# A change to a kernel

A Trainium2 kernel in raw Bass. Each change is traced through the code before it is run; then its result is given, and at the end why.

## The inputs

From the reference program:

~~~python
D_MODEL = 1024
BATCH = 1
SEQ = 128
DEPTH = 2
DEC_BATCH = 1
DEC_SEQ = 256
PAST_LEN = 128
GRID_W = 64
D_FOURIER = 256
N_FOURIER_GROUPS = 4
FOURIER_GROUP_DIM = D_FOURIER // N_FOURIER_GROUPS
NA_HEADS = 8
NA_HEAD_DIM = 64
D_NA = NA_HEADS * NA_HEAD_DIM
NA_MAX_ROWS = 8
NA_COLS = 16
NA_COL_BLOCK = 16
NA_BAND = 32
POOL_WINDOWS = (2, 4, 8, 16)
N_POOL_GROUPS = 4
D_POOL = 256
POOL_GROUP_DIM = D_POOL // N_POOL_GROUPS
D_IN = D_FOURIER + 3 * D_NA + D_POOL
IN_SPLITS = (D_FOURIER, D_FOURIER + D_NA, D_FOURIER + 2 * D_NA, D_FOURIER + 3 * D_NA)
N_BRANCHES = 3
PEER_HEADS = 8
PEER_N_KEYS = 128
PEER_N_EXPERTS = PEER_N_KEYS * PEER_N_KEYS
PEER_D_KEY = 256
PEER_TOPK = 16
TOKEN_BLOCK = 128
DENSE_BLOCK_THRESHOLD = 2048
EPS = 1e-6
NEG_INF = -1e30
kernel_name = "hybrid_dit_fnet_natten_pool_peer_step"
_drawn_inputs = setup_inputs
def setup_inputs(seed: int = 0) -> dict:
    key = jax.random.key(seed)
    ks = jax.random.split(key, 32)
    def nrm(k, shape, scale):
        return jax.random.normal(k, shape, jnp.float32) * scale
    return {
        "x_prompt": nrm(ks[0], (BATCH, SEQ, D_MODEL), 1.0),
        "x_sample": nrm(ks[1], (DEC_BATCH, DEC_SEQ, D_MODEL), 1.0),
        "cache_k": nrm(ks[2], (DEC_BATCH, DEPTH, NA_HEADS, PAST_LEN, NA_HEAD_DIM), 1.0),
        "cache_v": nrm(ks[3], (DEC_BATCH, DEPTH, NA_HEADS, PAST_LEN, NA_HEAD_DIM), 1.0),
        "c": nrm(ks[4], (DEC_BATCH, D_MODEL), 1.0),
        "c_ctx": nrm(ks[5], (D_MODEL,), 1.0),
        "w_ada": nrm(ks[6], (DEPTH, D_MODEL, 6 * D_MODEL), D_MODEL ** -0.5),
        "b_ada": nrm(ks[7], (DEPTH, 6 * D_MODEL), 0.02),
        "g_attn": 1.0 + nrm(ks[8], (DEPTH, D_MODEL), 0.02),
        "g_ffn": 1.0 + nrm(ks[9], (DEPTH, D_MODEL), 0.02),
        "w_in": nrm(ks[10], (DEPTH, D_MODEL, D_IN), D_MODEL ** -0.5),
        "w_fourier": nrm(ks[11], (DEPTH, D_FOURIER, D_MODEL), D_FOURIER ** -0.5),
        "w_pool_grp": nrm(ks[12], (DEPTH, N_POOL_GROUPS, POOL_GROUP_DIM, POOL_GROUP_DIM), POOL_GROUP_DIM ** -0.5),
        "pool_scale": 1.0 + nrm(ks[13], (DEPTH, D_POOL), 0.02),
        "w_pool": nrm(ks[14], (DEPTH, D_POOL, D_MODEL), D_POOL ** -0.5),
        "rel_bias": nrm(ks[15], (DEPTH, NA_HEADS, 2 * NA_MAX_ROWS - 1, 2 * NA_COLS - 1), 0.1),
        "w_attn": nrm(ks[16], (DEPTH, D_NA, D_MODEL), D_NA ** -0.5),
        "w_gate": nrm(ks[17], (DEPTH, D_MODEL, N_BRANCHES * D_MODEL), D_MODEL ** -0.5),
        "b_gate": nrm(ks[18], (DEPTH, N_BRANCHES * D_MODEL), 0.02),
        "w_out": nrm(ks[19], (DEPTH, D_MODEL, D_MODEL), D_MODEL ** -0.5),
        "peer_wq": nrm(ks[20], (DEPTH, D_MODEL, PEER_HEADS * PEER_D_KEY), D_MODEL ** -0.5),
        "peer_keys": nrm(ks[21], (DEPTH, PEER_HEADS, 2, PEER_N_KEYS, PEER_D_KEY // 2), (PEER_D_KEY // 2) ** -0.5),
        "peer_u": nrm(ks[22], (DEPTH, PEER_N_EXPERTS, D_MODEL), D_MODEL ** -0.5),
        "peer_v": nrm(ks[23], (DEPTH, PEER_N_EXPERTS, D_MODEL), PEER_HEADS ** -0.5),
        "g_final": 1.0 + nrm(ks[24], (D_MODEL,), 0.02),
    }
def setup_inputs(seed=0):
    import zlib
    import numpy as np
    out = dict(_drawn_inputs(seed))
    spreads = {}
    factors = {'pool_scale': 3.218, 'rel_bias': 4.103, 'b_gate': 4.513, 'g_final': 7.979, 'g_ffn': 3.432}
    for name, (base, spread) in spreads.items():
        noise = np.random.default_rng([zlib.crc32(name.encode()), seed]).standard_normal(out[name].shape)
        drawn = base * np.exp(spread * noise) if base else spread * noise
        out[name] = __import__('jax').numpy.asarray(drawn.astype(out[name].dtype))
    for name, factor in factors.items():
        out[name] = (out[name] * factor).astype(out[name].dtype)
    return out
~~~

## The kernel

This version passes the check below. Parts that the changes do not touch are left out, as marked.

~~~python
from contextlib import ExitStack
import concourse.bass as bass
from concourse import mybir
from concourse.alu_op_type import AluOpType as ALU
F32 = mybir.dt.float32
F32R = mybir.dt.float32r
U32 = mybir.dt.uint32
ACT = mybir.ActivationFunctionType
AX = mybir.AxisListType.X
P = 128
D = 1024
DEPTH = 2
TB = 3
T = TB * P
KC = D // P
HEADS = 8
DH = 64
GRID = 64
RB = 15 * 31
KEYS = 128
# ... lines 21 to 25 left out
UW = 1024
HB = 512
QB = 256
SLOTS = 4
U_IN = 0
U_GF = U_IN + 2 * KC
U_WF = U_GF + KC
U_GP = U_WF + 2
# ... lines 34 to 36 left out
U_OUT = U_WA + 4
U_Q = U_OUT + KC
U_PEER = U_Q + 2 * KC
UNITS = U_PEER
PAIRS = UNITS // 2
assert UNITS % SLOTS == 0
EUNITS = 2 * KEYS
EPAIRS = EUNITS // 2
ORDER = [("u", 0), ("u", 1)] + [x for n in range(2, KEYS) for x in (("u", n), ("v", n - 2))] + [("v", KEYS - 2), ("v", KEYS - 1)]
UAT = {n: i for i, (kind, n) in enumerate(ORDER) if kind == "u"}
VAT = {n: i for i, (kind, n) in enumerate(ORDER) if kind == "v"}
TE = T - P
PICKS = HEADS * TOPK
GBUF = 4
# ... lines 51 to 57 stand in the diff
BESIDE_P = {U_GF + 1: ("z", 0), U_GF + 2: ("z", 1), U_GF + 3: ("f", 0), U_GF + 4: ("z", 2), U_GF + 5: ("p", 0), U_GF + 6: ("d", 0),
            U_GF + 7: ("s", 0), U_GP: ("s", 1), U_GP + 2: ("y", 0), U_GP + 4: ("t", 0), U_GP + 6: ("t", 1), U_GA: ("v", 0)}
ADA_AT = {}
for _p, _u in ((2, U_IN + KC), (3, U_GF), (4, U_GP)):
    for _k in range(KC):
        ADA_AT[_u + _k] = (_p, _k)
TURN_PARTS = 5
for _k in range(TURN_PARTS, KC):
    ADA_AT[U_Q + 4 + _k - TURN_PARTS] = (5, _k)
ADA_ORDER = [ADA_AT[_u] for _u in sorted(ADA_AT) if _u < U_OUT] + [(5, _k) for _k in range(KC)]
TURN_LOADS = {U_OUT: (0, 1), U_OUT + 2: (2, 3), U_OUT + 4: (4,)}
MODS_AT = {U_GF + 3: ("ada", 2), U_GF + 6: ("gate", 0), U_GP + 3: ("ada", 3), U_GA + 3: ("ada", 4)}
# ... lines 70 to 76 left out
for _i in range(len(BESIDE), 2 * (U_WA - U_GF)):
# ... lines 78 to 83 left out
UBUF, VBUF = 5, 8
AHEAD = 5
V_IN_STAGE = {1: 0, 3: 1}
AFTER_SAMPLES = {u: UNITS - SLOTS + u for u in range(SLOTS)}
GT = 16
BY_POOL = (0, 3)
BY_DVE = 1
BY_ACT = 2
GN = 8
GGROUPS = KEYS // GN
# ... lines 94 to 100 stand in the diff
assert len(STAGE_UNIT) == NSTG
def _bank_tables():
    acc_use, acc_free, n, freed = {}, [], 0, {"v": 0, "a": 0}
    def modulated(m, parts):
        nonlocal n
        for p in parts:
            acc_use["ada", m, p] = n
# ... lines 108 to 138 left out
    for l in range(DEPTH):
        for k in range(KC):
            small("v", ("hs", l, k))
        for u in range(U_GF, U_OUT):
# ... lines 143 to 145 left out
            small("v", *[("bs", l) + x for i in (0, 1) for x in BESIDE[2 * (u - U_GF) + i]])
# ... lines 147 to 156 left out
        def stage(u):
            if u in STAGE_AT:
                small("a", *[("g", l, 4 * STAGE_AT[u] + n) for n in range(4)])
        for u in range(U_GF, U_OUT):
# ... lines 161 to 167 left out
        for u in range(U_OUT + 1, U_Q + 1):
            stage(u)
        small("a", *[("h2p", l, g) for g in range(2)])
        for u in range(U_Q + 1, U_Q + KC):
            stage(u)
        small("a", *[("h2a", l, g) for g in range(2)])
        for u in range(U_Q + KC, U_PEER):
            stage(u)
            if u in QUERY_P:
                small("a", (QUERY_P[u][0], l, QUERY_P[u][1]))
        small("a", ("qp", l, 2), ("qp", l, 3), ("sp", l, 2), ("sp", l, 3))
# ... lines 179 to 182 left out
def build(nc, a, o):
    with ExitStack() as ctx:
# ... lines 185 to 200 left out
        raw = sb("raw", [P, SLOTS, UW])
        whi = sb("whi", [P, SLOTS, UW], F32R)
        wlo = sb("wlo", [P, SLOTS, UW], F32R)
# ... lines 204 to 212 left out
        BIAS = part(2048, 4096, r=("p (b h n) -> p b h n", dict(b=2, h=HEADS)))
# ... lines 214 to 219 left out
        S = part(8192, 768, r=("p (s n) -> p s n", dict(s=2)))
# ... lines 221 to 293 left out
        UROWS = part(B0 + 1024, UBUF * D, r=("p (b n) -> p b n", dict(b=UBUF)))
# ... lines 295 to 297 left out
        GATEA = sb("gatea", [P, PICKS])
# ... lines 299 to 302 left out
        mask = sb("mask", [P, GRID])
# ... lines 304 to 327 left out
        bias_rows = nc.dram_tensor("bias_rows", (DEPTH * HEADS, GRID, RB), F32, kind="Internal").ap()
        toeplitz = nc.dram_tensor("toeplitz", (DEPTH, GRID, HEADS, 7 * GRID), F32, kind="Internal").ap()
        acc_done = sem("acc_done")
        acc_free = {"v": sem("acc_free_dve"), "a": sem("acc_free_act")}
        aux_done = sem("aux_done")
# ... lines 333 to 341 left out
        ada_landed = [sem(f"ada_landed{i}") for i in range(SLOTS)]
# ... lines 343 to 351 left out
        raw_landed = [sem(f"raw_landed{i}") for i in range(SLOTS)]
# ... lines 353 to 383 left out
        topp_ready = sem("topp_ready")
        expp_ready = sem("expp_ready")
        rowid_ready = sem("rowid_ready")
        urow_landed = [sem(f"urow_landed{i}") for i in range(UBUF)]
# ... lines 388 to 399 left out
        att_landed = sem("att_landed")
# ... lines 401 to 437 left out
        expert_hi = sem("expert_hi")
        u_split = sem("u_split")
        v_split = sem("v_split")
# ... lines 441 to 456 left out
        def _(sp):
            def modulation(n):
                v = a["w_ada"][bass.ds(n, 1)].rearrange("o (k p) n -> p (o k) n", p=P)
                for i in range(EARLY * KC):
                    p, k = i // KC, i % KC
                    if i >= SLOTS:
                        sp.wait_ge(ada_used, n * (EARLY * KC) + i + 1 - SLOTS)
                    elif n:
                        sp.wait_ge(raw_used, n * UNITS - SLOTS + i + 1)
                    sp.dma_start(raw[:, i % SLOTS, :], v[:, k, p * D:(p + 1) * D]).then_inc(ada_landed[i % SLOTS], 16)
            def layer(l, last):
                def weights(w, n0, i0=0):
                    v = w[bass.ds(l, 1)].rearrange("o (k s p) n -> p (o k) s n", p=P, s=2)
                    return lambda i: v[:, i + i0, :, n0:n0 + UW]
# ... lines 471 to 475 left out
                def prompt_units(u0, u1, w, n0):
                    v = w[bass.ds(l, 1)].rearrange("o (k p) n -> p (o k) n", p=P)
                    for i, u in enumerate(range(u0, u1)):
                        if u in AFTER_SAMPLES:
                            wait_lo(sp, l, AFTER_SAMPLES[u])
                        else:
                            sp.wait_ge(raw_used, l * UNITS + u + 1 - SLOTS)
                        sp.dma_start(raw[:, u % SLOTS, :], v[:, i, n0:n0 + UW]).then_inc(raw_landed[u % SLOTS], 16)
                        if u - STORE_BEHIND in STAGE_AT:
                            store_stage(STAGE_AT[u - STORE_BEHIND])
                def pairs(u0, u1, source):
                    for i, u in enumerate(range(u0, u1, 2)):
                        if u >= SLOTS:
                            wait_lo(sp, l, u - 3)
                        elif l:
                            sp.wait_ge(u_split, l * KEYS)
                            sp.wait_ge(v_split, l * KEYS)
                        else:
                            sp.wait_ge(ada_used, EARLY * KC - 2 + u)
                        for s in (0, 1):
                            if u - 2 + s in ADA_AT:
                                part_of_modulation(*ADA_AT[u - 2 + s])
                        for k in TURN_LOADS.get(u, ()):
                            part_of_modulation(5, k)
                        sp.dma_start(raw[:, u % SLOTS:u % SLOTS + 2, :], source(i)).then_inc(pair_landed[u // 2 % 2], 16)
                def part_of_modulation(p, k):
# ... lines 502 to 506 left out
                    v = a["w_ada"][bass.ds(l, 1)].rearrange("o (k p) n -> p (o k) n", p=P)
                    sp.dma_start(ADA[:, i % ADA_SLOTS, :], v[:, k, p * D:(p + 1) * D]).then_inc(part_landed[i % ADA_SLOTS], 16)
                pairs(U_IN, U_IN + 4, weights(a["w_in"], 0))
                if l == 0:
                    sp.wait_ge(bias_rows_stored, 16)
                    for n in range(DEPTH):
                        for h in range(HEADS):
                            src = bass.AP(tensor=bias_rows.tensor, offset=(n * HEADS + h) * GRID * RB + 4 * 31 + 15,
                                          ap=[[RB - 1, GRID], [31, 7], [1, GRID]])
                            sp.dma_start(toeplitz[n, :, h, :].rearrange("q (r k) -> q r k", r=7), src).then_inc(toeplitz_stored, 16)
                pairs(U_IN + 4, U_IN + 8, weights(a["w_in"], 0, 2))
                pairs(U_IN + 8, U_IN + 12, weights(a["w_in"], UW))
                sp.wait_ge(layer_free, l + 1)
                sp.wait_ge(toeplitz_stored, 16 * DEPTH * HEADS)
# ... lines 521 to 541 stand in the diff
                sp.wait_ge(gtb_free, l * 2 + 1)
                sp.dma_start(GTB, a["b_gate"][bass.ds(l, 1), 2:3, :].to_broadcast([P, NB, D])).then_inc(bgate_landed, 16)
                pairs(U_GP + 4, U_WP, weights(a["w_gate"], 2 * UW, 2))
                pairs(U_WP, U_GA, weights(a["w_pool"], 0))
                pairs(U_GA, U_GA + 4, weights(a["w_gate"], UW))
                sp.wait_ge(gtb_free, l * 2 + 2)
                sp.dma_start(GTB, a["b_gate"][bass.ds(l, 1), 1:2, :].to_broadcast([P, NB, D])).then_inc(bgate_landed, 16)
                pairs(U_GA + 4, U_WA, weights(a["w_gate"], UW, 2))
                pairs(U_WA, U_OUT, weights(a["w_attn"], 0))
                sp.wait_ge(rows_stored, l * 32 + 16)
                sp.wait_ge(att_done, l + 1)
                sp.dma_start(GATE1, gate_rows[bass.ds(l, 1), 0, 1, :].to_broadcast([P, D])).then_inc(gate1_landed, 16)
                pairs(U_OUT, U_Q, weights(a["w_out"], 0))
                pairs(U_Q, U_Q + 4, weights(a["peer_wq"], 0))
                sp.wait_ge(out_done, l + 1)
                sp.dma_start(KEYT, a["keys"][bass.ds(l, 1)].rearrange("o p h n -> (o p) h n")).then_inc(keys_landed, 16)
                pairs(U_Q + 4, U_Q + 8, weights(a["peer_wq"], 0, 2))
                pairs(U_Q + 8, U_PEER, weights(a["peer_wq"], UW))
                store_gates(1)
                prompt_units(U_IN, U_IN + 8, a["w_in"], 0)
                for t, src in ((dft_p, "dft_p"), (pool_p, "pool_p")):
                    sp.dma_start(t, a[src]).then_inc(pconst_landed, 16)
                for g in range(2):
                    sp.dma_start(GTBP[:, g, :], a["b_gate"][bass.ds(l, 1), 2 * g, :].to_broadcast([P, D])).then_inc(bgate_landed_p, 16)
                sp.dma_start(GATE1P, gate_rows[bass.ds(l, 1), 0, 0, :].to_broadcast([P, D])).then_inc(gate1p_landed, 16)
                prompt_units(U_IN + 8, U_GF, a["w_in"], UW)
                prompt_units(U_GF, U_WF, a["w_gate"], 0)
                sp.wait_ge(zp_ready, l * 4 + 4)
                for n0, out in ((768, o["new_k"]), (1280, o["new_v"])):
                    sp.dma_start(out[bass.ds(l, 1)].rearrange("o h t d -> (o t) h d"),
                                 ZP[:, n0:n0 + 512].rearrange("p (h d) -> p h d", h=HEADS)).then_inc(kv_stored, 16)
                prompt_units(U_WF, U_GP, a["w_fourier"], 0)
                prompt_units(U_GP, U_WP, a["w_gate"], 2 * UW)
                sp.wait_ge(gtbp_free, l + 1)
                sp.dma_start(GTBP[:, 0, :], a["b_gate"][bass.ds(l, 1), 1, :].to_broadcast([P, D])).then_inc(bgate_landed_p, 16)
                prompt_units(U_WP, U_GA, a["w_pool"], 0)
                prompt_units(U_GA, U_WA, a["w_gate"], UW)
                prompt_units(U_WA, U_OUT, a["w_attn"], 0)
                sp.wait_ge(att_done_p, l + 1)
                sp.dma_start(KEYTP, a["keys"][bass.ds(l, 1)].rearrange("o p h n -> (o p) h n")).then_inc(keysp_landed, 16)
                prompt_units(U_OUT, U_Q, a["w_out"], 0)
                prompt_units(U_Q, U_Q + 8, a["peer_wq"], 0)
                prompt_units(U_Q + 8, U_PEER, a["peer_wq"], UW)
                def group(g, s, used):
                    if used is not None:
                        sp.wait_ge(w_ready, l * KEYS + used)
                    sp.dma_start(GCH[:, s].rearrange("p t n -> p (t n)"),
                                 gmat[bass.ds(g, 1)].rearrange("o p n -> (o p) n")).then_inc(group_landed[s], 16)
                def expert_pair(q, half):
                    sp.dma_start(raw[:, 2 * half:2 * half + 2, :].rearrange("p s n -> p (s n)"),
                                 a["experts"][bass.ds(q, 1)].rearrange("o p n -> (o p) n")).then_inc(expert_landed[half], 16)
                if not last:
# ... lines 594 to 597 left out
                for q in range(2):
                    if last:
# ... lines 600 to 603 left out
                if last:
# ... lines 605 to 611 left out
                for q in range(2, 4):
                    sp.wait_ge(u_split, l * KEYS + q)
                    if q > 2:
                        sp.wait_ge(v_split, l * KEYS + q - 2)
# ... lines 616 to 618 left out
                sp.dma_start(GATE2, gate_rows[bass.ds(l, 1), 1, 1, :].to_broadcast([P, D])).then_inc(gate2_landed, 16)
                sp.dma_start(GATE2P, gate_rows[bass.ds(l, 1), 1, 0, :].to_broadcast([P, D])).then_inc(gate2p_landed, 16)
                if last:
                    sp.dma_start(GFIN, a["g_final"].to_broadcast([P, D])).then_inc(gfin_landed, 16)
                for q in range(4, EPAIRS):
                    sp.wait_ge(u_split, l * KEYS + q)
                    sp.wait_ge(v_split, l * KEYS + q - 2)
# ... lines 626 to 640 left out
        def _(pool):
# ... lines 642 to 653 left out
            def lo(value, slot):
                pool.wait_ge(hi_ready, value)
                pool.tensor_tensor(wlo[:, slot], raw[:, slot], whi[:, slot].bitcast(F32), ALU.subtract).then_inc(lo_ready, 1)
            def gather_u(l, j):
                if l * PICKS + j >= UBUF:
                    pool.wait_ge(urow_used, l * PICKS + j - UBUF + 1)
                pool.indirect_dma_start(UROWS[:, j % UBUF, :], None, a["u_rows"],
                                        bass.IndirectOffsetOnAxis(ap=ROWID[:, j:j + 1], axis=0))\
                    .then_inc(urow_landed[j % UBUF], 16)
            def gather_v(l, j):
                if j >= VBUF:
                    pool.wait_ge(vrow_used, l * PICKS + j - VBUF + 1)
                pool.indirect_dma_start(VROWS[:, j % VBUF, :], None, a["v_rows"],
                                        bass.IndirectOffsetOnAxis(ap=ROWID[:, j:j + 1], axis=0))\
                    .then_inc(vrow_landed[j % VBUF], 16)
            def layer(l):
                lo(l * UNITS + 1, 0)
                root(2 * l)
                for s in range(1, SLOTS):
                    lo(l * UNITS + s + 1, s)
                with pool.Fori(1, U_GF // SLOTS) as i:
                    for s in range(SLOTS):
                        lo(l * UNITS + i * SLOTS + s + 1, s)
                if l:
                    root_prompt(2 * l)
                with pool.Fori(U_GF // SLOTS, (U_Q + 4) // SLOTS) as i:
                    for s in range(SLOTS):
                        lo(l * UNITS + i * SLOTS + s + 1, s)
                root(2 * l + 1)
                with pool.Fori(0, (UNITS - U_Q - 4) // SLOTS) as i:
                    for s in range(SLOTS):
                        lo(l * UNITS + i * SLOTS + U_Q + 4 + s + 1, s)
# ... lines 686 to 699 left out
                for i in range(NSTG):
                    for n in BY_POOL:
                        if i:
                            pool.wait_ge(aux_done, AUX_USE["g", l, 4 * (i - 1) + n] + 1)
                        for j in range(4 * n, 4 * n + 4):
                            t = i * GT + j
                            x = pool.tensor_scalar(HOT2[:, j, :], iota[:], SELT[:, 1, t:t + 1], None, ALU.is_equal)
                        x.then_inc(hot2_ready, 1)
# ... lines 708 to 715 stand in the diff
                        s = V_IN_STAGE[n]
# ... lines 717 to 722 stand in the diff
                pool.tensor_tensor(spare[:], eps[:], eps[:], ALU.add)
                pool.drain()
                pool.tensor_tensor(spare[:], eps[:], nhalf[:], ALU.pow)
            root_prompt(0)
            for l in range(DEPTH):
                layer(l)
# ... lines 729 to 731 left out
        def _(act):
            def columns(n):
                for t, src in ((bada, "bada"), (gcol, "gcol")):
                    act.dma_start(t[:], a[src][bass.ds(n, 1)].rearrange("o p s k -> (o p) s k")).then_inc(cols_landed, 16)
                act.dma_start(pscale[:], a["pool_scale"][bass.ds(n, 1)].rearrange("o p s -> (o p) s")).then_inc(cols_landed, 16)
                for g in range(4):
                    act.dma_start(wpg[64 * (g % 2):64 * (g % 2) + 64, g // 2, 64 * (g % 2):64 * (g % 2) + 64],
                                  a["w_pool_grp"][bass.ds(n, 1), g].rearrange("o c e -> (o c) e")).then_inc(cols_landed, 16)
# ... lines 740 to 763 left out
            def layer(l, last):
# ... lines 765 to 779 left out
                def hi(u, l=l):
                    q = u // 2
                    act.wait_ge(pair_landed[q % 2], l * (8 * PAIRS) + 16 * (q // 2 + 1))
                    if u >= SLOTS:
                        act.wait_ge(unit_used, l * UNITS + u + 1 - SLOTS)
# ... lines 785 to 787 left out
                    act.activation(whi[:, u % SLOTS], raw[:, u % SLOTS], ACT.Copy).then_inc(hi_ready, 1)
                for u in range(U_IN + 1 if l else U_IN, U_GF + 2):
                    hi(u)
                    if u == U_IN + KC + 2:
                        passed("s", "in0", z(0), (0,))
                    if u == U_IN + KC + 3:
                        passed("s", "in0", z(0), (1,))
                    if u == U_IN + KC + 6 and l:
                        squares_prompt(2 * l)
                def exps(i):
# ... lines 798 to 800 left out
                    act.activation(PR[:, i % 2], S[:, i % 2], ACT.Exp, bias=nmax[:, i % 2:i % 2 + 1],
# ... lines 802 to 807 left out
                for u in range(U_GF, U_OUT):
                    i = 2 * (u - U_GF)
                    hi(u + 2)
                    if u == U_GF:
# ... lines 812 to 817 left out
                    if u in (U_WF, U_WP):
                        modulation(l, 3 + (U_WF, U_WP).index(u))
                    if u in (U_WF, U_WP, U_WA):
                        sigmoid((U_WF, U_WP, U_WA).index(u))
                for u in range(U_OUT + 2, U_Q + KC + 2):
                    if u == U_Q + 4:
                        squares(2 * l + 1)
                    hi(u)
                hi(U_Q + KC + 2)
# ... lines 827 to 838 left out
                hi(U_Q + KC + 3)
                hi(U_Q + KC + 4)
                queries(0)
                hi(U_Q + KC + 5)
                hi(U_Q + KC + 6)
                scores(0, 0)
                hi(U_Q + KC + 7)
# ... lines 846 to 876 left out
                def exps_prompt(g):
                    act.wait_ge(s_ready_p, l * 2 + g + 1)
                    v = SP[:, g]
                    act.activation(v, v, ACT.Exp).then_inc(p_ready_p, 1)
# ... lines 881 to 884 left out
                def exps_top(t):
                    act.wait_ge(top_ready, l * NB + t + 1)
                    act.activation(SEL[:, t, 2], SEL[:, t, 2], ACT.Exp).then_inc(exp_ready, 1)
# ... lines 888 to 897 left out
                def stage(u):
                    i = STAGE_AT[u]
                    s = i % 2
                    if i >= 2:
                        act.wait_ge(stage_stored[s], l * (8 * NSTG) + 16 * (i // 2))
                    for n in range(4):
                        use = AUX_USE["g", l, 4 * i + n]
                        act.wait_ge(aux_done, use + 1)
                        act.activation(STG[s][:, :, 4 * n:4 * n + 4, :].rearrange("p g t n -> p t g n"),
                                       aux[use % 2][:].rearrange("p (t g n) -> p t g n", t=4, n=GN), ACT.Copy)\
                           .then_inc(aux_free["a"], 1)
                    act.drain().then_inc(stage_ready, 1)
                    if i + 1 < NSTG:
                        hot_act(i + 1)
                columns_prompt("hp", 0)
                passed("p", "in0", zp(0))
                act.drain().then_inc(zp_ready, 2)
                passed("p", "in1", zp(D))
                act.drain().then_inc(zp_ready, 2)
                small_prompt("z", 0, small_ready_p)
                small_prompt("z", 1, small_ready_p)
                small_prompt("f", 0, small_ready_p)
                small_prompt("z", 2, small_ready_p)
# ... lines 921 to 931 stand in the diff
                sigmoid_prompt(1)
                stage(U_GA)
                small_prompt("v", 0, att_done_p)
                stage(U_GA + 2)
                stage(U_GA + 4)
                stage(U_GA + 6)
                stage(U_WA)
# ... lines 939 to 948 left out
                stage(U_Q)
                columns_prompt("h2p", 1)
                stage(U_Q + 2)
                stage(U_Q + 5)
# ... lines 953 to 957 left out
                stage(U_Q + 8)
                def queries_prompt(j):
                    evacuated(PQTP[:, 4 * j:4 * j + 4, :].rearrange("p k t -> p (k t)"), ("qp", l, j), HB)
                    if j % 2:
                        act.drain().then_inc(pqtp_ready, 1)
                def scores_prompt(j):
                    evacuated(ZP[:, j * HB:(j + 1) * HB], ("sp", l, j), HB)
                    if j % 2:
# ... lines 966 to 975 stand in the diff
                    queries_prompt(j)
                for j in range(2, 4):
                    scores_prompt(j)
                if not last:
# ... lines 980 to 992 stand in the diff
                        act.wait_ge(w_ready, l * KEYS + n - 1)
                    act.activation(ACTB[:, n % 2], aux[n % 2][:, 0:TS], ACT.Gelu_apprx_tanh).then_inc(act_ready, 1)
                    if 1 <= n < KEYS - 2:
                        expert_hi_of(UAT[n + 2])
                    elif n == KEYS - 2:
                        expert_hi_of(VAT[KEYS - 2])
# ... lines 999 to 1002 left out
                    if 1 <= n < KEYS - 2:
                        if n >= 2:
                            act.wait_ge(v_done, l * KEYS + n - 1)
                        expert_hi_of(VAT[n])
                    elif n == KEYS - 2:
                        act.wait_ge(v_done, l * KEYS + KEYS - 3)
                        expert_hi_of(VAT[KEYS - 1])
# ... lines 1010 to 1012 left out
                    act.activation(COEF[:, n:n + 1], GELU[:, n:n + 1], ACT.Copy, scale=GATEA[:, n:n + 1]).then_inc(coef_ready, 1)
                if not last:
                    hi(U_IN, l + 1)
                squares(2 * l + 2)
                if last:
# ... lines 1018 to 1025 left out
            act.dma_start(bias_rows, rb.rearrange("n (o c) -> n o c", o=1).to_broadcast([DEPTH * HEADS, GRID, RB]))\
# ... lines 1027 to 1034 left out
        def _(pe):
# ... lines 1036 to 1064 left out
            def modulation(n):
                for p in range(EARLY):
                    for k in range(KC):
                        i = p * KC + k
                        pe.wait_ge(ada_landed[i % SLOTS], n * (16 * EARLY * KC // SLOTS) + 16 * (i // SLOTS + 1))
                        conditioned(n, p, k, raw[:, i % SLOTS, :], ada_used)
# ... lines 1071 to 1073 left out
            def layer(l, last):
                def prompt_unit(u, x, use, first, last):
                    pe.wait_ge(raw_landed[u % SLOTS], l * (16 * UNITS // SLOTS) + 16 * (u // SLOTS + 1))
                    s = u % SLOTS
                    for h in range(2):
                        if first:
                            open_acc(use + h)
                        mm = pe.matmul(accum(use + h)[:], x, raw[:, s, h * HB:(h + 1) * HB], start=first, stop=last)
                        if last:
                            mm.then_inc(acc_done, 1)
                    (pe.drain() if last else mm).then_inc(raw_used, 1)
                def unit(u, lt, chunk, use, first, last, beside=None):
                    wait_lo(pe, l, u)
                    s = u % SLOTS
                    for h in range(2):
                        if beside and h:
                            beside()
                        for t in range(NB):
# ... lines 1092 to 1094 left out
                            for n, (x, w) in enumerate(((lh, whi), (lh, wlo), (ll, whi))):
                                mm = pe.matmul(accum(use + NB * h + t)[:], x, w[:, s, h * HB:(h + 1) * HB],
                                               start=first and n == 0, stop=last and n == 2)
                            if last:
                                mm.then_inc(acc_done, 1)
                    (pe.drain() if last else mm).then_inc(unit_used, 1)
# ... lines 1101 to 1114 left out
                def stage(u):
                    i = STAGE_AT[u]
                    for n in range(4):
                        b = bank("g", l, 4 * i + n)
                        if n == 0:
                            pe.wait_ge(hot1_ready, l * NSTG + i + 1)
                        if n == BY_ACT:
                            pe.wait_ge(hot3_ready, l * NSTG + i + 1)
                        if n in BY_POOL:
                            pe.wait_ge(hot2_ready, (l * NSTG + i) * len(BY_POOL) + BY_POOL.index(n) + 1)
                        for j in range(4):
                            mm = pe.matmul(b[:, j * P:(j + 1) * P], HOT1[:, i % 2, 4 * n + j, :], HOT2[:, 4 * n + j, :], start=True, stop=True)
                        mm.then_inc(aux_done, 1)
# ... lines 1128 to 1205 left out
                turned_pass("hs", XN, xn(1), U_IN, ACC_USE["s", l, "in0"], 0)
# ... lines 1207 to 1210 left out
                for k in range(KC):
                    unit(U_IN + KC + k, (LTh, LTl), k, ACC_USE["s", l, "in1"], k == 0, k == KC - 1)
                def small(kind, i):
# ... lines 1214 to 1224 left out
                    if (kind, i) == ("s", 0):
                        pe.wait_ge(qk_ready, l + 1)
                        pe.wait_ge(att_landed, l * (16 * 6) + 16 * 6)
# ... lines 1228 to 1263 left out
                for name, lt, c0 in (("gf", (LTh, LTl), 0), ("wf", (BTh, BTl), 0), ("gp", (LTh, LTl), 0), ("wp", (BTh, BTl), 6),
                                     ("ga", (LTh, LTl), 0), ("wa", (BTh, BTl), 2)):
                    u0, n = next((u, n) for m, u, n in PASSES if m == name)
                    if u0 == U_WF:
# ... lines 1268 to 1270 left out
                    for k in range(n):
                        i = 2 * (u0 + k - U_GF)
# ... lines 1273 to 1287 left out
                turned_pass("h2s", XN, xn(2), U_Q, ACC_USE["s", l, "q0"], 2 * KC)
# ... lines 1289 to 1302 left out
                for k in range(KC):
# ... lines 1304 to 1318 left out
                    unit(U_Q + KC + k, (LTh, LTl), k, ACC_USE["s", l, "q1"], k == 0, k == KC - 1)
# ... lines 1320 to 1332 left out
                for name, x, c0 in (("gf", HTP, 0), ("wf", BTP, 0), ("gp", HTP, 0), ("wp", BTP, 6), ("ga", HTP, 0), ("wa", BTP, 2)):
                    u0 = next(u for m, u, n in PASSES if m == name)
                    def beside_p(k, u0=u0):
# ... lines 1336 to 1339 left out
                        if u0 + k == U_WF:
# ... lines 1341 to 1358 left out
                stage(U_Q)
                pe.wait_ge(xn_ready_p, l * 2 + 2)
                turn_prompt("h2p", XNP)
                prompt_pass("q0", HTP, 0, staged(U_Q, halves(htp_ready, l * 4 + 2)))
# ... lines 1363 to 1367 left out
                def query_prompt(j):
                    if j % 2 == 0:
                        pe.wait_ge(pqp_ready, l * 2 + j // 2 + 1)
                    b = bank("qp", l, j)
# ... lines 1372 to 1383 left out
                def beside_q(k):
                    u = U_Q + KC + k
                    if u in STAGE_AT:
                        stage(u)
                    if u in QUERY_P:
                        kind, j = QUERY_P[u]
                        (query_prompt if kind == "qp" else score_prompt)(j)
# ... lines 1391 to 1395 left out
                if not last:
# ... lines 1397 to 1400 left out
                def reduce_u(n, slot, b):
                    pe.wait_ge(u_split, n + (l * KEYS + 1))
                    for c in range(KC):
                        for i, (w, x) in enumerate(((whi, LTh), (whi, LTl), (wlo, LTh))):
# ... lines 1405 to 1407 left out
                def expand_v(n, slot, j, first, last):
                    pe.wait_ge(v_split, n + (l * KEYS + 1))
                    pe.wait_ge(w_ready, n + (l * KEYS + 1))
                    for h in range(2):
                        for t in range(NB):
                            ah, al = (x[:, j, t * P:(t + 1) * P] for x in (AH, AL))
                            for i, (x, w) in enumerate(((ah, whi), (ah, wlo), (al, whi))):
                                mm = pe.matmul(accum(c_v + NB * h + t)[:], x, w[:, slot, h * HB:(h + 1) * HB],
                                               start=(first and i == 0), stop=(last and i == 2),
                                               skip_group_check=True)
                            if last:
                                mm.then_inc(acc_done, 1)
                    (pe.drain() if last else mm).then_inc(v_done, 1)
                def keys(k, head, tail):
                    for j in range(4):
# ... lines 1423 to 1426 left out
                        expand_v(n, VAT[KEYS - 4 + j] % SLOTS if tail else VAT[4 + j] % SLOTS, j, head and j == 0, tail and j == 3)
                for key in [("sp", l, 3)] if last else [("sp", l, 3), ("ada", l + 1, EARLY - 1)]:
# ... lines 1429 to 1441 left out
        def _(dve):
# ... lines 1443 to 1486 left out
            def layer(l, last):
# ... lines 1488 to 1494 left out
                def split(h, lo, src):
                    dve.tensor_copy(h, src)
                    dve.drain()
                    return dve.tensor_tensor(lo, src, h.bitcast(F32), ALU.subtract)
                def scores_softmax(i):
# ... lines 1500 to 1503 left out
                    dve.tensor_tensor(SP[:, i], s, maxp[:, i].rearrange("p (c o) -> p c o", o=1).to_broadcast([P, 4, P]), ALU.subtract)\
# ... lines 1505 to 1547 left out
                def columns(kind, chunks, evacuate, between=None):
                    for k in range(KC):
# ... lines 1550 to 1553 left out
                        dve.tensor_tensor(LTl[:, k], chunks[:, k], LTh[:, k].bitcast(F32), ALU.subtract).then_inc(ht_ready, 1)
# ... lines 1555 to 1595 left out
                def pick_places(pab, place1, place2, far_row):
                    dve.tensor_scalar(far_row, place1[:, 0], float(ROW_SPLIT), None, ALU.is_ge)
                    dve.scalar_tensor_tensor(pab[:, 0], place2[:, 0], float(ROW_SPLIT - TOPK), place1[:, 0], ALU.add, ALU.subtract)
                    dve.tensor_tensor(pab[:, 1], place2[:, 1], place1[:, 1], ALU.subtract)
# ... lines 1600 to 1613 left out
                def dot(j):
                    if j == 0:
                        dve.wait_ge(h2a_ready, l + 1)
                    dve.wait_ge(urow_landed[j % UBUF], 16 * (l * len(range(j % UBUF, PICKS, UBUF)) + j // UBUF + 1))
                    u = UROWS[:, j % UBUF, :]
                    dve.scalar_tensor_tensor(u, u, 1.0, H2A, ALU.mult, ALU.mult, accum_out=DOT[:, j:j + 1]).then_inc(urow_used, 1)
                def small(kind, i):
# ... lines 1621 to 1651 left out
                    elif kind == "s":
                        dve.tensor_tensor(S[:, s, 0:TS], b[:, 0:TS], BIAS[:, t, h, :], ALU.add)
# ... lines 1654 to 1689 left out
                            x.then_inc(m_ready, 1)
                    if n < 2 and 1 in halves:
                        x.then_inc(gtb_free, 1)
                def bias_masked():
                    dve.wait_ge(const_landed, 16 * 3)
                    dve.wait_ge(att_landed, l * (16 * 6) + 16 * 6)
                    bv = BIAS.rearrange("p b h (r n) -> p (b h r) n", r=4)
# ... lines 1697 to 1703 stand in the diff
                        if kind == "ada":
                            modulation(l, which)
                        else:
                            gate_rows_of(which)
                    for half in range(2):
                        for kind, j in BESIDE[2 * i + half]:
                            small(kind, j)
                        if half == 0 and u in (U_GP, U_GA):
# ... lines 1712 to 1717 left out
                    for u1, n, name in ((U_WF, 0, "gf"), (U_WP, 1, "gp"), (U_WA, 2, "ga")):
# ... lines 1719 to 1761 left out
                def indexed(t):
                    s = t % 2
                    places(POS.rearrange("p h k -> p (h k)"), PLACE1, PLACE2)
                    dve.tensor_tensor(SEL[:, t, 2], TOP, TOP[:, :, 0:1].to_broadcast([P, HEADS, TOPK]), ALU.subtract)
                    dve.drain().then_inc(top_ready, 1)
                    pick_places(PABf[:, s], PLACE1, PLACE2, FAR_ROW)
                    if t:
                        dve.wait_ge(index_ready, l * (NB - 1) + t)
                    for q in range(2):
                        one_hot(OH[q], PAB[:, s, q])
                    if t < NB - 1:
                        dve.drain().then_inc(place_ready, 1)
                    else:
                        dve.drain()
                        for q in range(2):
                            index = SIF[:, s, :, q, :].rearrange("p h (o a) -> p h o a", o=1).to_broadcast([P, HEADS, TOPK, TOPK])
                            dve.tensor_tensor(OH[q], OH[q], index, ALU.mult)
                        dve.drain()
                        for q in range(2):
                            dve.tensor_reduce(SEL[:, t, q], OH[q], AX, ALU.add)
                        dve.drain()
# ... lines 1783 to 1786 left out
                def stage(i):
                    if i >= 2:
                        dve.wait_ge(aux_done, AUX_USE["g", l, 4 * (i - 2) + 3] + 1)
                    for j in range(GT):
                        t = i * GT + j
                        dve.tensor_scalar(HOT1[:, i % 2, j, :], iota[:], SELT[:, 0, t:t + 1], SELT[:, 2, t:t + 1], ALU.is_equal, ALU.mult)
                    at = 4 * BY_DVE
                    if i:
                        dve.wait_ge(aux_done, AUX_USE["g", l, 4 * (i - 1) + BY_DVE] + 1)
                    dve.tensor_tensor(HOT2[:, at:at + 4, :], iota[:].rearrange("p (o n) -> p o n", o=1).to_broadcast([P, 4, P]),
                                      SELT[:, 1, i * GT + at:i * GT + at + 4].rearrange("p (t o) -> p t o", o=1).to_broadcast([P, 4, P]),
                                      ALU.is_equal)
                    dve.drain().then_inc(hot1_ready, 1)
                top_keys(0, 1)
                chosen(0)
# ... lines 1802 to 1811 stand in the diff
                gates(1)
                merge_prompt(0, "wf")
                selection(0)
                selection(1).then_inc(selt_ready, 1)
                stage(0)
                gate_prompt(1, "gp")
                stage(1)
# ... lines 1819 to 1825 left out
                merge_prompt(2, "wa")
                stage(7)
                stage(8)
                stage(9)
                stage(10)
                dve.wait_ge(gate1p_landed, l * 16 + 16)
                residual_prompt(lambda h: accu(ACC_USE["p", l, "out"] + h)[:], GATE1P, XTMPP)
# ... lines 1833 to 1838 stand in the diff
                    top16([(ZP[:, k * P:(k + 1) * P], SVP[:, k, :], SIP[:, k, :]) for k in range(8 * m, 8 * m + 8)])
                    dve.drain()
                dve.tensor_copy(SIFP.rearrange("p h q k -> p (h q) k"), SIP)
                candidates(CANDP, SVP.rearrange("p (h q) k -> p h q k", q=2))
                top16([(CANDP[:, h], TOPP[:, h, :], POSP[:, h, :]) for h in range(HEADS)])
                dve.drain()
# ... lines 1845 to 1850 stand in the diff
                    dve.drain()
                    index = SIFP[:, :, q, :].rearrange("p h (o a) -> p h o a", o=1).to_broadcast([P, HEADS, TOPK, TOPK])
                    dve.tensor_tensor(OHP, OHP, index, ALU.mult)
                    dve.drain()
                    dve.tensor_reduce(SELP[:, q], OHP, AX, ALU.add)
                    dve.drain()
                dve.scalar_tensor_tensor(ROWF, SELPf[:, 0], float(KEYS), SELPf[:, 1], ALU.mult, ALU.add)
                dve.drain()
                dve.tensor_scalar(ROWID[:], ROWF, float(l * KEYS * KEYS), None, ALU.add)
                dve.drain().then_inc(rowid_ready, 1)
                if not last:
                    for p in range(EARLY):
# ... lines 1863 to 1874 stand in the diff
                        dve.wait_ge(group_landed[s], l * (8 * GGROUPS) + 16 * (n // (2 * GN) + 1))
                    dve.wait_ge(act_ready, l * KEYS + n + 1)
                    dve.tensor_tensor(ACTB[:, j], ACTB[:, j], GCH[:, s, :, n % GN], ALU.mult).then_inc(mul_ready, 1)
                    if 1 <= n < KEYS - 2:
                        expert_lo(UAT[n + 2])
                    elif n == KEYS - 2:
                        expert_lo(VAT[KEYS - 2])
# ... lines 1882 to 1884 left out
                    dve.tensor_tensor(AL[:, n % 4], ACTB[:, j], AH[:, n % 4].bitcast(F32), ALU.subtract).then_inc(w_ready, 1)
                    dot(n)
                    dve.drain().then_inc(dot_ready, 1)
                    if 1 <= n < KEYS - 2:
                        expert_lo(VAT[n])
                    elif n == KEYS - 2:
                        expert_lo(VAT[KEYS - 1])
# ... lines 1892 to 1895 left out
                if last:
# ... lines 1897 to 1914 left out
def _constants():
# ... lines 1916 to 1918 left out
    qc = np.arange(P)[:, None] % GRID
    kc = np.arange(GRID)[None, :]
    start = np.clip(qc - 8, 0, GRID - 16)
# ... lines 1922 to 1947 left out
def kernel(**inputs):
# ... lines 1949 to 1960 left out
    for name in ("w_ada", "w_in", "w_fourier", "w_pool_grp", "w_pool", "w_attn", "w_gate", "w_out", "peer_wq", "rel_bias"):
# ... lines 1962 to 1967 left out
    experts = np.empty((DEPTH, EPAIRS, P, 2, UW), np.float32)
    for i, (kind, n) in enumerate(ORDER):
# ... lines 1970 to 1972 left out
    arrays["experts"] = experts.reshape(DEPTH * EPAIRS, P, 2 * UW)
# ... lines 1974 to 1982 left out
~~~

## The check

Each version is built for the chip and then run in the instruction-level simulator with its race detector on. The run must end, and the outputs must be finite and agree with the reference within bounds. A version can fail by a data race, a semaphore race, a deadlock, NaN or inf, wrong values, a read of memory that it has not written, or a refusal by the build. The simulator fills memory that was never written with NaN and refuses most reads of bytes that still belong to an earlier tile.

## Change 1, to the kernel above

~~~diff
--- before.py
+++ after.py
@@ -51,7 +51,7 @@
 assert len(ORDER) == EUNITS
 NB = 2
 TS = NB * P
-QUERY_P = {U_Q + KC + 2: ("qp", 0), U_Q + KC + 3: ("qp", 1), U_Q + KC + 5: ("sp", 0), U_Q + KC + 6: ("sp", 1)}
+QUERY_P = {U_Q + KC + 1: ("qp", 0), U_Q + KC + 2: ("qp", 1), U_Q + KC + 3: ("sp", 0), U_Q + KC + 4: ("sp", 1)}
 PASSES = (("in0", U_IN, KC), ("in1", U_IN + KC, KC), ("gf", U_GF, KC), ("wf", U_WF, 2), ("gp", U_GP, KC), ("wp", U_WP, 2),
           ("ga", U_GA, KC), ("wa", U_WA, 4), ("out", U_OUT, KC), ("q0", U_Q, KC), ("q1", U_Q + KC, KC))
 BY_ACT_PASSES = ("in0", "in1", "q0", "q1")
@@ -94,7 +94,7 @@
 NSTG = TS // GT
 TURN_SEL = {U_GP + 7: 0, U_WP: 1}
 STAGE_UNIT = [U_GA, U_GA + 2, U_GA + 4, U_GA + 6, U_WA, U_WA + 2, U_OUT, U_OUT + 2, U_OUT + 4, U_OUT + 6,
-              U_Q, U_Q + 2, U_Q + 5, U_Q + 8, U_Q + 12, U_Q + 15]
+              U_Q, U_Q + 2, U_Q + 5, U_Q + 8, U_Q + 11, U_Q + 14]
 STAGE_AT = {u: i for i, u in enumerate(STAGE_UNIT)}
 STORE_BEHIND = 5
 ROOT_BEHIND = STAGE_AT[U_Q]
@@ -521,21 +521,27 @@
                 sp.wait_ge(mods_ready, l * 6 + EARLY)
                 for t, src in ((dft_s, "dft_s"), (pool_s, "pool_s")):
                     sp.dma_start(t, a[src]).then_inc(sconst_landed, 16)
-                pairs(U_IN + 12, U_GF, weights(a["w_in"], UW, 2))
+                pairs(U_IN + 12, U_IN + 14, weights(a["w_in"], UW, 2))
                 sp.dma_start(KCT, a["cache_k"][bass.ds(l, 1)].rearrange("o p c n -> (o p) c n")).then_inc(att_landed, 16)
-                for b in range(2):
-                    for r2 in range(2):
-                        r = 2 * b + r2
-                        sp.dma_start(BIAS[64 * r2:64 * r2 + 64, b],
-                                     toeplitz[bass.ds(l, 1), :, :, (3 - r) * GRID:(7 - r) * GRID]
-                                     .rearrange("o q h n -> (o q) h n")).then_inc(att_landed, 16)
+                def bias_part(r):
+                    b, r2 = r // 2, r % 2
+                    sp.dma_start(BIAS[64 * r2:64 * r2 + 64, b],
+                                 toeplitz[bass.ds(l, 1), :, :, (3 - r) * GRID:(7 - r) * GRID]
+                                 .rearrange("o q h n -> (o q) h n")).then_inc(att_landed, 16)
+                bias_part(0)
+                pairs(U_IN + 14, U_GF, weights(a["w_in"], UW, 3))
+                bias_part(1)
                 sp.dma_start(VC.rearrange("p (h d) -> p h d", h=HEADS),
                              a["cache_v"][bass.ds(l, 1)].rearrange("o h k d -> (o k) h d")).then_inc(att_landed, 16)
                 sp.dma_start(GTB, a["b_gate"][bass.ds(l, 1), 0:1, :].to_broadcast([P, NB, D])).then_inc(bgate_landed, 16)
                 def store_gates(g):
                     sp.wait_ge(rows_ready, l * 2 + g + 1)
                     sp.dma_start(gate_rows[bass.ds(l, 1), g].rearrange("o s (k p) -> (o s k) p", p=P), gate_r[:, g, :]).then_inc(rows_stored, 16)
-                pairs(U_GF, U_WF, weights(a["w_gate"], 0))
+                pairs(U_GF, U_GF + 2, weights(a["w_gate"], 0))
+                bias_part(2)
+                pairs(U_GF + 2, U_GF + 4, weights(a["w_gate"], 0, 1))
+                bias_part(3)
+                pairs(U_GF + 4, U_WF, weights(a["w_gate"], 0, 2))
                 pairs(U_WF, U_GP, weights(a["w_fourier"], 0))
                 pairs(U_GP, U_GP + 4, weights(a["w_gate"], 2 * UW))
                 store_gates(0)
@@ -708,8 +714,8 @@
                     if i == ROOT_BEHIND:
                         root_prompt(2 * l + 1)
                 pool.wait_ge(rowid_ready, l + 1)
-                for j in range(UBUF):
-                    gather_u(l, j)
+                gather_u(l, 0)
+                gather_u(l, 1)
                 pool.wait_ge(aux_done, AUX_USE["g", l, TS // 4 - 1] + 1)
                 for n in range(KEYS + AHEAD):
                     if n in V_IN_STAGE:
@@ -717,6 +723,8 @@
                         pool.wait_ge(stage_stored[s], (l + 1) * (8 * NSTG))
                     if n < KEYS:
                         gather_v(l, n)
+                    if n + 2 < UBUF:
+                        gather_u(l, n + 2)
                     if n >= AHEAD and n - AHEAD + UBUF < PICKS:
                         gather_u(l, n - AHEAD + UBUF)
                 pool.drain()
@@ -921,11 +929,11 @@
                 small_prompt("p", 0, four_done_p)
                 small_prompt("d", 0, small_ready_p)
                 exps_top(0)
-                exps_top(1)
                 exps_prompt(0)
                 sigmoid_prompt(0)
                 exps_prompt(1)
                 small_prompt("y", 0, four_done_p)
+                exps_top(1)
                 small_prompt("t", 0, pt_ready_p)
                 small_prompt("t", 1, pt_ready_p)
                 hot_act(0)
@@ -966,10 +974,10 @@
                         act.drain().then_inc(scoresp_ready, 1)
                 for j in range(2):
                     queries_prompt(j)
-                stage(U_Q + 12)
+                stage(U_Q + 11)
                 for j in range(2):
                     scores_prompt(j)
-                stage(U_Q + 15)
+                stage(U_Q + 14)
                 passed("p", "q1", zp(D))
                 act.drain().then_inc(pqp_ready, 1)
                 for j in range(2, 4):
@@ -980,13 +988,17 @@
                     columns(l + 1)
                     for p in range(EARLY):
                         modulation(l + 1, p)
-                act.wait_ge(topp_ready, l + 1)
-                act.activation(GATEA[:], GATEA[:], ACT.Exp).then_inc(expp_ready, 1)
                 def expert_hi_of(i):
                     act.wait_ge(expert_landed[i // 2 % 2], l * (8 * EPAIRS) + 16 * (i // 4 + 1))
                     act.activation(whi[:, i % SLOTS], raw[:, i % SLOTS], ACT.Copy).then_inc(expert_hi, 1)
-                for i in range(SLOTS):
-                    expert_hi_of(i)
+                if last:
+                    for i in range(SLOTS):
+                        expert_hi_of(i)
+                act.wait_ge(topp_ready, l + 1)
+                act.activation(GATEA[:], GATEA[:], ACT.Exp).then_inc(expp_ready, 1)
+                if not last:
+                    for i in range(SLOTS):
+                        expert_hi_of(i)
                 for n in range(KEYS):
                     act.wait_ge(u_done, l * KEYS + n + 1)
                     if n >= 2:
@@ -1697,7 +1709,7 @@
                     dve.tensor_tensor(bv, bv, mask[:].rearrange("p (o n) -> p o n", o=1).to_broadcast([P, 2 * HEADS * 4, GRID]), ALU.add)
                 for i in range(U_OUT - U_GF):
                     u = U_GF + i
-                    if u == U_GF:
+                    if u == U_WF:
                         bias_masked()
                     if u in MODS_AT:
                         kind, which = MODS_AT[u]
@@ -1802,10 +1814,10 @@
                 indexed(0)
                 top_keys(1, 1)
                 chosen(1)
-                indexed(1)
                 scores_softmax(0)
                 gate_prompt(0, "gf")
                 scores_softmax(1)
+                indexed(1)
                 gates(0)
                 probabilities_prompt(0)
                 probabilities_prompt(1)
@@ -1833,6 +1845,10 @@
                 normalise_prompt(2 * l + 1)
                 for i in range(11, NSTG):
                     stage(i)
+                def expert_lo(i):
+                    dve.wait_ge(expert_hi, l * EUNITS + i + 1)
+                    dve.tensor_tensor(wlo[:, i % SLOTS], raw[:, i % SLOTS], whi[:, i % SLOTS].bitcast(F32), ALU.subtract)\
+                       .then_inc(v_split if ORDER[i][0] == "v" else u_split, 1)
                 gatea = GATEA[:].rearrange("p (h k) -> p h k", h=HEADS)
                 for m in range(2):
                     dve.wait_ge(scoresp_ready, l * 2 + m + 1)
@@ -1845,6 +1861,9 @@
                 places(POSP.rearrange("p h k -> p (h k)"), PLACE1P, PLACE2P)
                 dve.tensor_tensor(gatea, TOPP, TOPP[:, :, 0:1].to_broadcast([P, HEADS, TOPK]), ALU.subtract)
                 dve.drain().then_inc(topp_ready, 1)
+                if last:
+                    for i in range(SLOTS):
+                        expert_lo(i)
                 pick_places(PABPf, PLACE1P, PLACE2P, FAR_ROWP)
                 for q in range(2):
                     one_hot(OHP, PABP[:, q])
@@ -1863,12 +1882,9 @@
                         modulation(l + 1, p)
                 dve.wait_ge(expp_ready, l + 1)
                 shares(gatea)
-                def expert_lo(i):
-                    dve.wait_ge(expert_hi, l * EUNITS + i + 1)
-                    dve.tensor_tensor(wlo[:, i % SLOTS], raw[:, i % SLOTS], whi[:, i % SLOTS].bitcast(F32), ALU.subtract)\
-                       .then_inc(v_split if ORDER[i][0] == "v" else u_split, 1)
-                for i in range(SLOTS):
-                    expert_lo(i)
+                if not last:
+                    for i in range(SLOTS):
+                        expert_lo(i)
                 for n in range(KEYS):
                     j, s = n % 2, n // GN % 2
                     if n % GN == 0:
~~~

### Trace

**Step 1. The hunks, in order.**
- QUERY_P: prompt query and score work moves to U_Q+9, +10, +11, +12.
- STAGE_UNIT: the last two stages move to U_Q+11 and U_Q+14.
- SP: KCT and BIAS part 0 go after pair U_IN+12, part 1 after the w_in pairs, part 2 after pair U_GF, part 3 after pair U_GF+2; `att_landed` is touched.
- Pool: two u gathers come first, the other three inside the loop; UROWS, `urow_landed`.
- ACT: `exps_top(1)` moves behind `small_prompt("y", 0)`; the stage names change.
- ACT: in the last layer four `expert_hi_of` calls precede the `topp_ready` wait; whi, `expert_hi`.
- DVE: `bias_masked` moves from U_GF to U_WF.
- DVE: `indexed(1)` moves behind `scores_softmax(1)`.
- DVE: `expert_lo` is defined earlier; in the last layer its four calls follow `topp_ready`; wlo, `u_split`, `v_split`.

**Step 2. Does the aux order still agree between the table, PE and ACT?** KC = 8. `_bank_tables` walks u from U_Q+8: stage 13, then +9 qp0, +10 qp1, +11 stage 14 then sp0, +12 sp1, +14 stage 15. PE's `beside_q` tests `if u in STAGE_AT` first and QUERY_P second, so it gives the same list. ACT runs `stage(U_Q + 8)`, queries 0 and 1, `stage(U_Q + 11)`, scores 0 and 1, `stage(U_Q + 14)`. The three sequences are identical, and they are also the old order at different units.

**Step 3. Can qp0 at U_Q+9 or sp0 at U_Q+11 wait on something later?** `query_prompt(0)` waits for `pqp_ready` at l*2+1, raised after pass q0. That pass ends at U_Q+7, two units ahead. ACT's printed order has only stages 12 and 13 around it, both at or before U_Q+8. sp0 needs `pqtp_ready` from `queries_prompt(1)`, whose bank PE fills at U_Q+10. Scores write ZP[:, 0:512] and [512:1024] after PE has finished the sp banks, and PE had read the q0 queries before those. No cycle shows.

**Step 4. Are stages 14 and 15 still stored exactly once?** `prompt_units` stores for `u - STORE_BEHIND in STAGE_AT` with STORE_BEHIND = 5. The largest u is U_Q+15, so the largest stored stage unit is at most U_Q+10. Previously U_Q+12 and +15 were left for the tail code; now U_Q+11 and +14 are. 11 > 10, so the loop still leaves both to the unseen tail, the same two stages.

**Step 5. Weight indices of the split pairs.** `weights` returns v[:, i + i0]. U_IN+12 has i=0, i0=2, giving 2; U_IN+14 has i0=3, giving 3. For w_gate: U_GF gives 0, U_GF+2 gives 1, U_GF+4 and +6 give 2 and 3. The sources equal the old ones, and `u` still selects the slots and the semaphore parity.

**Step 6. att_landed.** There are six DMAs per layer: KCT, four parts, VC. Both printed waits ask l*96+96, the full total, so partial engine counts cannot satisfy them; the Trainium skill's DMA page warns only about intermediate values. Layer 1's loads follow `layer_free`. With r=0..3, b = r//2 and r2 = r%2 cover (0,0), (0,1), (1,0), (1,1) with sources (3-r)*64, as before.

**Step 7. Can the PE wait for part 3 block the loads that precede it?** Part 3 is issued after pair U_GF+2, whose wait is lo(U_GF-1). The hi of that unit needs `unit_used` of unit U_GF-4. PE's wait at ("s", 0) stands beside some unit at U_GF or later, so those units are already done. The DMA can be issued without PE passing s0. No deadlock.

**Step 8. Is the early write of KCT and part 0 ordered after the last user of those bytes?** Old gate: pair 14 waits lo(11), and hi(11) needs unit_used 8, so pass in0 is complete. New gate: pair 12 waits lo(9), hence unit_used 6. BIAS is `part(2048, 4096)`; if XN or some in0 scratch lies there, PE turns could still be reading it. The owners of words 2048..6143 and of KCT stand in left-out lines. `layer_free` and `mods_ready` are waited before both, and the printed lines show no overlap. This stays open, as a risk only.

**Step 9. Is BIAS masked before the first use?** The DVE s branch adds `BIAS[:, t, h, :]`. `bias_masked` now runs at i = 8, before half 16's smalls, where U_WF = U_GF+8. The first 16 halves must therefore hold no ("s", ...). The sample BESIDE table is left out. The prompt's list has z0, z1, f0, z2, p0, d0 before s0; doubled for two blocks, that takes about a dozen halves or more. Sixteen is plausible, not proved. An s earlier than this would read unmasked bias and give finite wrong values.

**Step 10. The moved indexed(1) and exps_top(1).** DVE: softmax 0, gate gf, softmax 1, `indexed(1)`, `gates(0)`. ACT: exps_top(0), exps_prompt(0), sigmoid_prompt(0), exps_prompt(1), y, exps_top(1). exps_prompt(1) needs softmax 1, which precedes indexed(1). sigmoid_prompt(0) needs gate gf, which precedes indexed(1) too. Does y need DVE work behind `gates(1)`? y is beside U_GP+2, and t0, which needs probabilities, is at U_GP+4, so PE reaches y first. `merge_prompt(0, "wf")` sits after `gates(1)`, but wf's banks need be freed only for a later pass, not the gp pass, if the accumulators rotate over the six banks beside two aux ones; that table is partly hidden. exps_top(1) then raises the exp count for `gates(1)`. `index_ready` comes from Pool after `place_ready` in indexed(0), unaffected. Whether OH shares bytes with SP is in hidden lines.

**Step 11. Pool gathers.** First j = 0, 1; then n=0 gives v0, u2; n=1 gives v1, u3; n=2 gives v2, u4; n=3 and 4 give v only; n=5 gives u5. Each j occurs once and in order, and the per-slot `urow_landed[j % 5]` counts are unchanged. Layer 1's gather_u(0) waits urow_used 124, right for slot reuse. All gathers occur no earlier than before. dot(3) now sits behind the n=1 `stage_stored` wait, but that store precedes any group read of gmat, so nothing waits in a circle.

**Step 12. Early experts in the last layer.** ACT's hi(0..3) wait on `expert_landed`; SP loads q=0 and 1 after the prompt weights. DVE raises `topp_ready` before waiting `expert_hi`, and ACT needs nothing from DVE between. wlo is written after expert_hi i+1, with the semaphore values as before. SP's q=2 load into slots 0,1 waits u_split 2, so both lo's have read raw. PE's reduce_u keeps its order behind the sp3 key. The prompt matmuls read only raw, so whi and wlo are idle unless hidden scratch uses them; both are separate `sb` tensors. DVE operands are in SBUF, as before.

**Step 13. Weighing.** No printed line fails. The riskiest access is BIAS: its early DMA after `pairs(U_IN + 12, U_IN + 14, ...)`, ordered in print by `layer_free`, `mods_ready` and lo(9), with its masking held back to U_WF. The `att_landed` total closes the landing side; the table of s units is unseen. If something fails, wrong values from an unmasked s or a race over aliased bytes would be first. The forecast is that it passes.

Verdict before the run: it passes the check (chance of passing: 77 in 100).

### Result

The version failed with a data race.

~~~text
RaceCondition: Single-core race (core 0)
READ(u) without proper synchronization with prior op WRITE(u) which is DVE instruction #66, but this READ is only synchronized with DVE instructions through #65.
Prior Instruction I-16073 : DVE TensorTensor wait:S[att_landed]>=96 out=[dt.float32@u_set+2048:[[23040, 128], [1, 4096]]] in=[dt.float32@u_set+2048:[[23040, 128], [1, 4096]], dt.float32@mask_set:[[64, 128], [0, 64], [1, 64]]] op=AluOpType.add 
Current Instruction I-16075 : DVE TensorTensor wait:S[aux_done]>=31 out=[dt.float32@u_set+8192:[[23040, 128], [1, 256]]] in=[dt.float32@aux0_set:[[512, 128], [1, 256]], dt.float32@u_set+2048:[[23040, 128], [1, 256]]] op=AluOpType.add 
~~~

## Trying a fix

The prior op, I-16073, is the in-place mask add in `bias_masked`: it waits `att_landed` >= 96 and writes all 4096 words of BIAS at 2048. That write is DVE instruction #66. I-16075, the `kind == "s"` add into S, reads BIAS words 2048..2303 (t = 0, h = 0) and has DVE completions only through #65; its own wait, `aux_done` >= 31, concerns PE. Moving the call from U_GF to U_WF set this off: U_WF is in no MODS_AT entry, and the loop goes straight on to `small`, so the add stands just behind its writer. Queue order does not complete that write. Step 9 weighed masking order only. A repair must complete the mask before `small`; a drain at the call does so and keeps the move.

~~~diff
--- before.py
+++ after.py
@@ -1712,4 +1712,5 @@
                     if u == U_WF:
                         bias_masked()
+                        dve.drain()
                     if u in MODS_AT:
                         kind, which = MODS_AT[u]
~~~

The drain finishes instruction #66 before any s add reads BIAS, in both layers, and raises no semaphore, so no count shifts and no new wait on another engine arises. The message's read begins at t = 0, h = 0, which fits the first score following the mask. What remains are faults the early stop could hide: bytes shared by the moved `indexed(1)`, the earlier KCT and BIAS loads, or the last layer's early expert splits. None shows in print. Chance of passing: 84 in 100.

The patched version passed the check.

The run confirms the cause: with the drain at the call the reported race is gone and no second fault shows; the patched version was not run on a chip. It cures the fault, for the mask write is now complete before any s score reads BIAS. It keeps the whole change. The other hunks passed together; no run tested them one by one.

## Why change 1 failed

The rule comes from the Trainium skill's VectorE page: program order on DVE does not by itself make a same-engine read-after-write safe. A semaphore wait can complete the write first, and so can an explicit drain, as in the patch. Before the change the call stood eight units earlier, and likely a drain or wait among the work between, whose lines are partly left out, covered the write.

The page measured a stale tail of about 32 bf16 columns, and one intervening DVE op removed the stale read. The score reads the start of BIAS, so harm on a chip is unclear.

The trace in hindsight. Step 9 went wrong. It asked only "is BIAS masked before the first use?", took issue order on DVE as completion order and did not look at the neighbour behind the moved call. Its own worry, an s before half 16, was a fair question but not the fault; the first s just after the call needed to be asked about as well.

Step 13 named the right buffer, BIAS, but put the risk in its early DMA, aliased bytes or an unmasked score, not in the missing order. Its "No printed line fails" does not hold: no drain or semaphore is printed between the mask add and the call of `small`. Step 8's possible overlap of the early loads was not reported, and the patched version keeps those loads. Step 7 is off by one without effect: `hi` of unit U_GF-1 waits for a count of U_GF-4 units, whose last is unit U_GF-5.

Step 11 has two slips, also without effect. The count of 124 is not what makes layer 1's reuse of UROWS slot 0 safe: its last user in layer 0 is `dot(125)`, which needs a count of 126. The `rowid_ready` wait gives the order, since DVE raises it in layer 1 after all of layer 0's dots. Nor do all gathers come no earlier than before: v gathers 0 to 2 now stand ahead of u gathers that used to precede them, though behind the same `rowid_ready`, `aux_done` and `stage_stored` waits.

To carry over. When a change brings a DVE write and its DVE reader closer together, check that a drain or semaphore wait covering that write still stands between the two. A reader's wait on PE supplies it only if the PE work it waits for is itself ordered after that write.
